# A change to a kernel

A Trainium2 kernel in Tile. Each change is traced through the code before it is run; then its result is given, and at the end why.

## The inputs

From the reference program:

~~~python
D_MODEL = 1024
BATCH = 1
SEQ = 128
DEPTH = 1
DEC_BATCH = 1
DEC_SEQ = 512
PAST_LEN = 256
GRID_W = 64
CHUNK = 128
N_RET_HEADS = 4
RET_DK = D_MODEL // 8
RET_DV = D_MODEL // 4
RET_QK = N_RET_HEADS * RET_DK
RET_V = N_RET_HEADS * RET_DV
N_SG_GROUPS = 4
SG_WIDTH = D_MODEL
SG_GROUP = SG_WIDTH // N_SG_GROUPS
D_FF = ((8 * D_MODEL // 3 + 127) // 128) * 128
N_MOD = 9
ROPE_THETA = 10000.0
EPS = 1e-6
IN_SIZES = (RET_QK, RET_QK, RET_V, RET_V, SG_WIDTH, SG_WIDTH, 2 * D_MODEL)
IN_WIDTH = sum(IN_SIZES)
IN_SPLITS = tuple(int(s) for s in np.cumsum(IN_SIZES)[:-1])
kernel_name = "hybrid_retention_gmlp_diffusion_step"
_first_inputs = setup_inputs
_narrow_inputs = setup_inputs
~~~

The reference program's inputs, by name, type and shape:

~~~text
x_prompt: float32 [1, 128, 1024]
x_sample: float32 [1, 512, 1024]
state_ret_fwd: float32 [1, 1, 4, 128, 256]
state_ret_bwd: float32 [1, 1, 4, 128, 256]
c: float32 [1, 1024]
c_ctx: float32 [1024]
w_ada: float32 [1, 1024, 9216]
b_ada: float32 [1, 9216]
g_norm: float32 [1, 6, 1024]
w_ffn1_in: float32 [1, 1024, 5632]
w_ffn1_out: float32 [1, 2816, 1024]
w_in: float32 [1, 1024, 7168]
ret_decay_logit: float32 [1, 2, 4]
g_ret: float32 [1, 1024]
w_ret_br: float32 [1, 1024, 1024]
g_sg: float32 [1, 1024]
b_sg: float32 [1, 1024]
w_sp: float32 [1, 4, 128, 128]
b_sp: float32 [1, 4, 128]
w_sg_br: float32 [1, 1024, 1024]
w_out: float32 [1, 1024, 1024]
w_ffn2_in: float32 [1, 1024, 5632]
w_ffn2_out: float32 [1, 2816, 1024]
~~~

## The kernel

This version passes the check below. Parts that the changes do not touch are left out, as marked.

~~~python
from collections import deque
from contextlib import ExitStack
import numpy as np
import concourse.bass as bass
import concourse.tile as tile
from concourse import mybir
from concourse._compat import with_exitstack
F32 = mybir.dt.float32
F32R = mybir.dt.float32r
I32 = mybir.dt.int32
BF16 = mybir.dt.bfloat16
AF = mybir.ActivationFunctionType
# ... lines 13 to 15 left out
KT = 8
T = 640
HT = T // 2
# ... lines 19 to 27 left out
NAHEAD = 5
# ... lines 29 to 31 left out
COLS = {"A": (0, NA), "B": (NA, T)}
GROUPS = {"A": ((0, NA, 0),), "B": ((NA, LAT, 0), (LAT, T, 1))}
@with_exitstack
def hybrid_kernel(ctx, tc, xT, wada, smalls, win1, wout1, wgrp, wmix, win2, wout2,
# ... lines 36 to 39 left out
    const = ctx.enter_context(tc.tile_pool(name="const", bufs=1))
    ring = ctx.enter_context(tc.tile_pool(name="ring", bufs=1))
    stat = ctx.enter_context(tc.tile_pool(name="stat", bufs=1))
    nrm = ctx.enter_context(tc.tile_pool(name="nrm", bufs=1))
    pm = ctx.enter_context(tc.tile_pool(name="pm", bufs=5, space=PSUM))
    px = ctx.enter_context(tc.tile_pool(name="px", bufs=3, space=PSUM))
    dram = ctx.enter_context(tc.tile_pool(name="dram", bufs=1, space=bass.MemoryType.DRAM))
    V, A, G, PE, SP = nc.vector, nc.scalar, nc.gpsimd, nc.tensor, nc.sync
# ... lines 48 to 50 left out
    def plain(ap, w, j, where=None):
        steps.append(("plain", len(src), w, j, where))
        last.append(len(steps) - 1)
        src.append((ap, w))
    def seven(apa, apb):
        for n in range(7):
            steps.append(("seven", len(src), n))
# ... lines 58 to 112 left out
                raw = ring.tile([P, KT * P], F32, tag="raw", name=f"raw{i}", bufs=RAW)
# ... lines 114 to 123 left out
    def ring_pair(name):
        owners.append([])
        return [ring.tile([P, KT * P], F32R, tag="w" + x, name=f"w{x}{name}", bufs=RING) for x in ("hi", "lo")]
    def half_slot(i, w):
# ... lines 128 to 132 left out
        owners[-1].append(i)
        return [x[:, o:o + w].rearrange("p (k j) -> p k j", j=P) for x in pair]
    S7 = {"add": (None, "V", "V", None, "V", None, "V"), "lo": ("V", "V", "V", "G", "V", "G", "V")}
    def do_add(i):
# ... lines 137 to 144 left out
        def add(dst, x, y):
            ENG[S7["add"][n]].tensor_tensor(dst, x, y, op=ALU.add)
# ... lines 147 to 149 left out
        elif n == 1:
            s = state["s1"] = add(state["sv"].tile([P, 512], F32, tag="s1", name=f"s1_{i}", bufs=1), a21, a22)
        elif n == 2:
            s = state["s2"] = add(state["sv"].tile([P, 512], F32, tag="s2", name=f"s2_{i}", bufs=1), state["s1"], a11)
# ... lines 154 to 159 left out
        else:
            s = add(a12, a12, state["s2"])
            del raws[r], raws[r + 1]
        parts_[i] = s.rearrange("p (k j) -> p k j", j=P)
    def do_hi(i):
# ... lines 165 to 167 left out
        else:
# ... lines 169 to 172 left out
            elif where is None:
                state["half"] = None
                hi, lo = map(view, ring_pair(i))
                owners[-1].append(i)
# ... lines 177 to 183 left out
    def do_lo(i, eng=None):
        kind, *_, n = steps[i]
        hi, lo = wts[i]
        eng = ENG[S7["lo"][n]] if kind == "seven" else eng or state["eng"] or (V if i % 2 else G)
# ... lines 188 to 222 left out
    def take(ahead=2, eng=None):
        i = state["use"]
        state["use"] += 1
        stream(i + 1 + ahead, eng)
        return wts.pop(i)
# ... lines 228 to 237 left out
    mods = const.tile([P, 2, 72], F32, name="mods")
# ... lines 239 to 248 left out
    F0 = stat.tile([P, KT, T], F32, name="F0")
    f1_cm = tc.tile_pool(name="pf1", bufs=1)
    F1 = f1_cm.__enter__().tile([P, KT, T], F32, name="F1")
# ... lines 252 to 258 left out
    HH = stat.tile([P, KT, T], F32R, name="HH")
    HL = stat.tile([P, KT, T], F32R, name="HL")
    xscr = dram.tile([P, KT, T], F32, name="xscr")
    gscr = dram.tile([2, KT, P, T], F32, name="gscr")
# ... lines 263 to 267 left out
        V.tensor_scalar(v, src, scale, EPS, op0=ALU.mult, op1=ALU.add)
# ... lines 269 to 274 left out
    def mm3(ps, w, h, ks, c0, c1, kk0=0, start=None, stop=None):
# ... lines 276 to 290 left out
    class Norm:
# ... lines 292 to 306 left out
        def add(self, sq, eng):
            if eng is PE:
                self.terms.append(sq)
            else:
                eng.tensor_tensor(self.acc, self.acc, sq, op=ALU.add)
        def colsum(self, cs=None):
# ... lines 313 to 315 left out
            self.R = cs
# ... lines 317 to 320 left out
        def rsqrt(self):
            nb = self.n // P
            self.rs = self.pool.tile([P, 4], F32, tag="rs", name=f"rs{self.tag}", bufs=2)[:, :nb]
            newton_rsqrt(self.pool, self.rs, self.R[:, 0:nb * P].rearrange("p (b j) -> p b j", j=P)[:, :, 0], 1.0 / 1024, self.tag)
        def spread(self):
            for b in range(self.n // P):
                PE.matmul(self.R[:, b * P:(b + 1) * P], lhsT=self.rs[:, b:b + 1].to_broadcast([P, P]), rhs=ident, start=True, stop=True)
    def ntmp(pool, n, name):
        return pool.tile([P, NA], F32, tag="ntmp", name=name, bufs=5)[:, :n]
    def h_pre(pool, part, R, X, k, si, mi, tag, act=False):
        c0, c1 = COLS[part]
        t = ntmp(pool, c1 - c0, f"ht{tag}{part}{k}")
        hf = ntmp(pool, c1 - c0, f"hf{tag}{part}{k}")
        V.tensor_tensor(t, X[:, k, c0:c1], R[:, :c1 - c0], op=ALU.mult)
        for g0, g1, g in GROUPS[part]:
            s, m = sv[:, g, si, k:k + 1], mods[:, g, mi * KT + k:mi * KT + k + 1]
            A.activation(HH[:, k, g0:g1], t[:, g0 - c0:g1 - c0], AF.Identity, bias=m, scale=s)
            if act:
                A.activation(hf[:, g0 - c0:g1 - c0], t[:, g0 - c0:g1 - c0], AF.Identity, bias=m, scale=s)
            else:
                V.tensor_scalar(hf[:, g0 - c0:g1 - c0], t[:, g0 - c0:g1 - c0], s, m, op0=ALU.mult, op1=ALU.add)
        return hf
    def h_post(part, hf, k, eng):
        c0, c1 = COLS[part]
        eng.tensor_tensor(HL[:, k, c0:c1], hf, r32(HH[:, k, c0:c1]), op=ALU.subtract)
    def x_tile(pool, part, R, X, Y, k, si, tag):
        c0, c1 = COLS[part]
        t = ntmp(pool, c1 - c0, f"xt{tag}{part}{k}")
        V.tensor_tensor(t, Y[:, k, c0:c1], R[:, :c1 - c0], op=ALU.mult)
        for g0, g1, g in GROUPS[part]:
            V.scalar_tensor_tensor(X[:, k, g0:g1], t[:, g0 - c0:g1 - c0], sv[:, g, si, k:k + 1], X[:, k, g0:g1],
                                   op0=ALU.mult, op1=ALU.add)
        return t
    adas = {"dma": 0, "use": 0}
    def ada_load(upto):
        while adas["dma"] < min(upto, 72):
            d = adas["dma"]
# ... lines 358 to 361 left out
            SP.dma_start(wa, wada[ADA[d]])
            adas[d] = wa
            adas["dma"] += 1
    def ada_lat(t):
        jk = pa.tile([P, 1024], BF16, tag="junk", name=f"junk{t}", bufs=1)
        V.tensor_tensor_reduce(out=jk, in0=adas[t], in1=cb[:, 0, :], scale=1.0, scalar=0.0,
                               op0=ALU.mult, op1=ALU.add, accum_out=mods[:, 0, ADA[t]:ADA[t] + 1])
    def ada_ctx(t):
        jk = pa.tile([P, 1024], BF16, tag="junk", name=f"junkc{t}", bufs=1)
        V.tensor_tensor_reduce(out=jk, in0=adas[t], in1=cb[:, 1, :], scale=1.0, scalar=0.0,
                               op0=ALU.mult, op1=ALU.add, accum_out=mods[:, 1, ADA[t]:ADA[t] + 1])
    def ada_step(n):
        for _ in range(n):
            t = adas["use"]
# ... lines 376 to 379 left out
            ada_ctx(t)
            adas["use"] += 1
            if t % 8 == 7:
                mod_done(ADA[t] // 8)
    ADA = [c * 8 + k for k in range(8) for c in (1, 0)] + list(range(16, 72))
    NORM_OF = {1: 0, 2: 1, 4: 2, 5: 3, 7: 4, 8: 5}
    def mod_first(k, g):
        m = mods[:, g, 0:16].rearrange("p (c k) -> p c k", c=2)[:, :, k]
        V.tensor_tensor(m, m, bada_s[:, 0:16].rearrange("p (c k) -> p c k", c=2)[:, :, k], op=ALU.add)
        V.scalar_tensor_tensor(sv[:, g, 0, k:k + 1], mods[:, g, 8 + k:9 + k], 1.0, gn[:, 0, k:k + 1], op0=ALU.add, op1=ALU.mult)
    def mod_done(c):
        V.tensor_tensor(mods[:, :, c * 8:c * 8 + 8], mods[:, :, c * 8:c * 8 + 8],
                        bada_s[:, c * 8:c * 8 + 8].unsqueeze(1).to_broadcast([P, 2, 8]), op=ALU.add)
        if c in NORM_OF:
            i = NORM_OF[c]
            gb = gn[:, i, :].unsqueeze(1).to_broadcast([P, 2, KT])
            src = mods[:, :, c * 8:c * 8 + 8]
# ... lines 397 to 400 left out
    class Boundary:
        def __init__(self, X, Y, SRC, kt, accumulate, si, sn, mn, tag, spill=None, out=None, pre=()):
            self.X, self.Y, self.SRC, self.kt, self.accumulate = X, Y, SRC, kt, accumulate
# ... lines 404 to 432 left out
        def op_e(self, p, m):
            c0, c1 = COLS[p]
            y, ps = self.Y[:, m, c0:c1], self.t.pop(("m" + p, m))
# ... lines 436 to 439 left out
        def op_q(self, p, m):
            c0, c1 = COLS[p]
            self.t["q" + p, m] = self.n1[p].square(self.Y[:, m, c0:c1])
# ... lines 443 to 452 left out
        def op_x(self, p, k):
            self.t["x" + p, k] = x_tile(nrm, p, self.n1[p].R, self.X, self.Y, k, self.si, self.tag)
# ... lines 455 to 459 left out
        def op_o(self, p, k=None, single=False):
# ... lines 461 to 463 left out
            else:
                k0 = k if single else k - 1
                SP.dma_start(self.out[:, k0:k + 1, c0:c1], self.X[:, k0:k + 1, c0:c1])
# ... lines 467 to 475 left out
        def op_h(self, p, k, eng):
            self.t["h" + p, k] = h_pre(nrm, p, self.n2[p].R, self.X, k, self.sn, self.mn, self.tag, eng is A)
        def op_l(self, p, k, eng):
            h_post(p, self.t.pop(("h" + p, k)), k, eng)
        def op_z(self, p, k):
            for g0, g1, g in GROUPS[p]:
                y = self.Y[:, k, g0:g1]
                A.activation(y, y, AF.Copy, scale=sv[:, g, self.si, k:k + 1])
        def op_r(self, p):
            c0, c1 = COLS[p]
            r = self.t["r" + p] = self.n1[p].acc
            A.copy(r, self.n1[p].R[:, :c1 - c0])
        def op_g(self, p, k, eng):
            c0, c1 = COLS[p]
            y = self.Y[:, k, c0:c1]
            eng.tensor_tensor(y, y, self.n1[p].R[:, :c1 - c0] if eng is V else self.t["r" + p], op=ALU.mult)
        def op_f(self, p, k, eng):
            x = self.X[:, k, slice(*COLS[p])]
            eng.tensor_tensor(x, x, self.Y[:, k, slice(*COLS[p])], op=ALU.add)
    ENG = {"V": V, "G": G, "A": A, "P": PE, "s": True}
    H = (HH, HL)
    nb = T - NA
    def psum(name):
        return pm.tile([P, 512], F32, tag="pm", name=name)
    def ffn(opener, Y, tag, lead, bgs, parts, defer=False):
# ... lines 501 to 507 left out
        def blockB(f, j, w, later=False, free=False):
            psB = (px if free else pm).tile([P, 512], F32, tag="px" if free else "pm", name=f"pB{tag}{f}")
            def one():
                mm3(psB[:, 0:nb], w[0], H, range(KT), NA, T)
            def two():
                mm3(psB[:, nb:2 * nb], w[1], H, range(KT), NA, T)
                evac(f, j, "B", psB[:, :nb], psB[:, nb:2 * nb])
# ... lines 515 to 519 left out
        for p, (f0, f1) in enumerate(parts):
# ... lines 521 to 531 left out
            while f < f1:
                pair = []
                for ab in "ab":
                    if lead:
                        pair.append(lead.pop(0))
                    else:
                        w, ps = take(), psum(f"p{ab}{tag}{f}")
                        mm3(ps[:, :NA], w, H, range(KT), 0, NA)
                        pair.append((w, ps))
# ... lines 541 to 549 left out
            if p < len(parts) - 1:
                for m in range(KT):
                    w = take()
                    for part in "AB":
# ... lines 554 to 556 left out
                        if p == 0:
                            A.copy(Y[:, m, c0:c1], ps[:, :c1 - c0])
                        else:
                            V.tensor_tensor(Y[:, m, c0:c1], Y[:, m, c0:c1], ps[:, :c1 - c0], op=ALU.add)
                    bgs(1)
        return f1 - f0, HID, deferred
    def right_forms(pool, h, TH, TL, tag):
# ... lines 564 to 567 left out
        def make(k):
# ... lines 569 to 574 left out
            def form(n, f, to, x, y, eng):
                def go():
# ... lines 577 to 584 left out
                    late.append(lambda: V.tensor_tensor(tl[n][:, k, :], t[to], r32(th[n][:, k, :]), op=ALU.subtract))
# ... lines 586 to 591 left out
        todo.append(lambda: late.popleft()())
        right = [(lambda k, n=n: (th[n][:, k, :], tl[n][:, k, :])) for n in range(4)]
        at = lambda kk, c: lambda k: (hh[:, kk + k, c * HT:(c + 1) * HT], hl[:, kk + k, c * HT:(c + 1) * HT])
        return [at(0, 0), right[0], right[1], at(q, 0), right[2], right[3], at(q, 1)], todo
    def pair7(name, forms, out):
        X, Yb, Z = {}, {}, {}
# ... lines 598 to 616 left out
        def q0():
            prod(0, X, "X", True)
            keep("p1")
        def q1():
            prod(1, Z, "Z", True)
        def q2():
            prod(2, X, "X", False)
            keep("u2")
        def q3():
            prod(3, Yb, "Y", True)
            out.c11(plus("p1", Yb[0]))
        def q4():
            prod(4, X, "X", False)
            keep("u3")
            out.c22(plus("u3", Z[0]))
        def q5():
            prod(5, X, "X", False)
            out.c21(X[0])
        def q6():
            prod(6, Z, "Z", False)
            out.c12(plus("u2", Z[0]))
        return q0, q1, q2, q3, q4, q5, q6
    def ffn7(HID, Y, tag, lead, open_forms, tasks, parts):
# ... lines 640 to 642 left out
        at = state["use"] - NE
# ... lines 644 to 658 left out
        def out_part(p, n):
# ... lines 660 to 665 left out
            def done(m, part, ps):
                y = Y[:, m, slice(*COLS[part])]
# ... lines 668 to 670 left out
                    V.tensor_tensor(y, y, ps, op=ALU.add)
                run_tasks(2)
            early = []
            def start(m):
                w = take7(at + m)
                early.extend((w, m, part, mul(w, m, part, range(n - 1))) for part in "AB")
            at = state["use"]
            state["use"] += KT
            start(0)
            yield
            start(1)
            for w, m, part, ps in early:
                done(m, part, mul(w, m, part, range(n - 1, n), ps))
            for m in range(2, KT):
                w = take7(at + m)
                for part in "AB":
                    done(m, part, mul(w, m, part, range(n)))
        f0, f1 = parts[0]
        pairs = list(zip(ws, pss))
        finish(lambda i: evac(i, "A", pss[2 * i][:, :NA], pss[2 * i + 1][:, :NA]))
        forms = close = None
        for j in range(f1 - f0):
            if j >= 2:
                while len(pairs) < 2 * j + 2:
                    i = state["use"]
                    state["use"] += 1
                    flow(i)
                    w, ps = wts[i], psum(f"p{tag}{j}{len(pairs) % 2}")
                    mm3(ps[:, :NA], w, H, range(KT), 0, NA)
                    pairs.append((w, ps))
                evac(j, "A", pairs[2 * j][1][:, :NA], pairs[2 * j + 1][1][:, :NA])
            psB = (px if j == 0 else pm).tile([P, 512], F32, tag="px" if j == 0 else "pm", name=f"pB{tag}{j}")
            for i in range(2):
                mm3(psB[:, i * nb:(i + 1) * nb], pairs[2 * j + i][0], H, range(KT), NA, T)
                run_tasks(2)
            evac(j, "B", psB[:, :nb], psB[:, nb:2 * nb])
            for i in range(2):
                del wts[at + 2 * j + i]
            if j < 3:
                flow(state["use"] - 1)
            if 2 * j + 2 == NE:
                forms, close = open_forms()
        for _ in out_part(0, f1 - f0):
            pass
        run_tasks(len(tasks))
        class Gated:
            def __init__(self, j):
                self.j = j
            def c11(self, s):
                A.activation(s, s, AF.Silu)
                self.s = s
            def c21(self, ps):
                V.scalar_tensor_tensor(self.s, ps, -1.0, self.s, op0=ALU.mult, op1=ALU.mult)
                put(self.j, 0, HT, self.s)
            def c22(self, s):
                self.b = s
            def c12(self, s):
                A.activation(s, s, AF.Silu)
                V.scalar_tensor_tensor(self.b, self.b, -1.0, s, op0=ALU.mult, op1=ALU.mult)
                put(self.j, HT, T, self.b)
        for p, (f0, f1) in enumerate(parts):
            if p == 0:
                continue
            held = ()
            for f in range(f0, f1):
                q = pair7(f"{tag}{f}", forms, Gated(f - f0))
                q[0]()
                for g in held:
                    g()
                for g in q[1:5]:
                    g()
                held = q[5:]
            out = out_part(p, f1 - f0) if p < len(parts) - 1 else iter(())
            next(out, None)
            for g in held:
                g()
            for _ in out:
                pass
        close()
        return f1 - f0
# ... lines 751 to 761 stand in the diff
        qA6 uA2V eA4 uA6G mA7 eA7 qA4 uA4G uA3G uA1G qA7 d0 uA7V cA nA G d1 sA xA2 xA3 xA0 xA5 G wB1 pA0 pA3 mB0
        yA3G mB1 mB4 eB1 xA1 pA5 pA1 pA2 xA4 eB0 xA6 xA7 pA6 qB0 pA4 yA5G yA2G yA1G eB4 yA6G pA7 yA7P wB3 wB5
        yA4P mB3 mB5 mB2 eB3 eB5 eB2 G qB4 qB3 qB2 qB1 qB5 uB3V uB5G uB2G uB4G CA NA mB6 eB6 V G qB6 uB6V SA
        hA0A mB7 uB1V eB7 lA0G qB7 uB7P hA1V lA1G hA2A lA2G cB nB k0:1 k0:2 k1:1 k1:2 sB k0:0 k2:2 k2:1 k1:0
        hA4A hA3A xB0"""
    B1B = """
        xB1 pB0 hA5A xB2 pB1 pB2 lA4G lA3G k2:0 k3:2 lA5G yB2G yB1G xB4 xB5 xB3 k4:2 K0:0 k3:1 K1:0 k4:1 k5:2
        k3:0 k5:1 k4:0 pB5 pB4 pB3 xB6 pB6 hA7A xB7 pB7 hA6V k5:0 yB7P yB5G yB3G yB4G yB6G lA7V lA6V CB k6:1
        k7:1 k6:2 NB E1 SB k6:0 k7:0 K0:1 hB0V hB1V hB2V k7:2 K0:2 lB0V E0 E2 lB1V lB2G hB3V hB4V lB3V lB4V hB6V
        hB5V lB5G lB6V hB7A lB7V K1:2 K1:1 k0:3 k1:3 k0:4 k1:4 k2:4 k2:3 k3:3 k3:4 k4:4 k4:3 k5:3 k6:3 k5:4 k7:3
        k6:4 k7:4 oA oB V V E3 E4"""
    B2A = """
        V G V wA0 mA0 mA1 mA2 wA3 G eA1 mA3 wA4 eA0 G eA3 qA0 qA3 qA1 mA5 mA6 mA4 eA2 G eA6 eA5 eA4 qA4 qA2 mA7
        qA6 qA5 eA7 uA1V uA2V uA5V wB0 qA7 uA6V uA4V uA3V uA7V cA mB0 nA wB1 sA mB1 eB0 G xA0 xA2 G xA1 xA7 xA4
        xA3 wB5 pA0 eB1 pA2 pA1 yA1G yA2G mB5 mB3 xA6 xA5 pA4 qB0 eB5 mB2 pA7 eB3 pA3 qB1 eB2 pA6 qB2 pA5 yA4G
        uB1G mB4 yA6P yA3V yA7V yA5V V G G qB3 CA uB2V NA uB3V mB6 SA eB6 eB4 qB4 hA0V qB5 hA1V lA0V uB4G mB7
        uB5G lA1G qB6 G eB7 hA2V qB7 hA4A k0:0 uB6V lA2V uB7V k0:1 k0:2 k0:3 k1:3 k0:4 cB hA3A k1:2 k1:0 k1:4
        hA5A nB sB k2:2 lA5V xB2 xB0 xB4 lA3G lA4G xB3 pB0 k3:2 k2:3 k2:0 pB4 pB2 hA6A xB1 pB3 pB1 yB4G k3:3
        k1:1 k2:4 k4:2 k0:5 k2:1 yB1P k3:1 k3:4 yB2G yB3G lA6G xB6 xB7 xB5 k5:2 k3:0 k4:0 k4:4 k4:3 k1:5 k5:3
        pB7 pB6 pB5 yB6V yB5V hA7V yB7G lA7G k6:2 k2:5 CB k6:3 k5:4 k4:1 NB k7:2 SB k5:0 k7:3 k6:4 k5:1 k3:5
        k4:5 k6:1 k6:0 k7:1 k7:0 k5:5 k6:5 k7:5 k7:4"""
    B2B = """
        hB1V hB7V hB0A hB2V hB3V hB4A lB2V lB3V lB0V hB5V lB7G lB1G hB6V lB6V lB4G E1 E0 lB5G"""
    B3 = """
        G V G V G G G V jA jB wA1 wA0 wA3 mA1 eA1 mA0 eA0 qA0 mA3 mA2 mA5 mA4 eA2 eA4 eA5 mA6 eA3 mA7 qA5 qA3 qA1 qA4 zA3 zA4 zA0 uA3V
        eA6 eA7 uA1G uA4G qA6 qA2 uA2G uA5V uA6V zA2 zA6 qA7 uA7V mB0 mB1 cA mB3 mB4 nA eB0 eB3 eB1 sA rA zA7
        qB0 zA1 qB1 mB2 mB5 mB6 eB4 gA4V fA4V gA3V fA3G gA2G fA2G gA6V fA6G uB1V gA7V fA7G gA0G fA0G eB2 eB5 qB3
        zA5 zB1 qB2 zB0 qB5 qB4 zB3 gA5V fA5V uB4V gA1G fA1G oA7 oA1 oA5 oA3 eB6 uB5V uB3V uB2V mB7 qB6 zB5 zB4
        eB7 uB6V qB7 uB7P cB zB7 zB6 zB2 nB sB rB gB4G gB0V gB1V fB0V oB0s fB4G oB4s gB3V gB2V fB1G oB1s fB2V
        oB2s gB7V fB3G oB3s gB5V fB7G gB6V fB5V oB5s oB7s fB6V oB6s"""
    def decays(pool, dst):
        e = pool.tile([P, 8], F32, name="lg_e")
        z = pool.tile([P, 8], F32, name="lg_z")
        z2 = pool.tile([P, 8], F32, name="lg_z2")
        acc = pool.tile([P, 8], F32, name="lg_acc")
        lg = pool.tile([P, 8], F32, name="lg")
        V.tensor_scalar(e, lgm, -1.0, None, op0=ALU.mult)
        V.tensor_tensor(e, e, lgm, op=ALU.min)
        A.activation(e, e, AF.Exp)
        yield
        V.tensor_scalar(z, e, 2.0, None, op0=ALU.add)
        V.reciprocal(z, z)
        V.tensor_tensor(z, z, e, op=ALU.mult)
        V.tensor_tensor(z2, z, z, op=ALU.mult)
        V.memset(acc, 1.0 / 19)
        for n in (17, 15, 13, 11, 9, 7, 5, 3, 1):
            V.tensor_tensor(acc, acc, z2, op=ALU.mult)
            V.tensor_scalar(acc, acc, 1.0 / n, None, op0=ALU.add)
            if n in (15, 9):
                yield
        V.tensor_tensor(acc, acc, z, op=ALU.mult)
        V.tensor_scalar(lg, lgm, 0.0, None, op0=ALU.min)
        V.scalar_tensor_tensor(lg, acc, -2.0, lg, op0=ALU.mult, op1=ALU.add)
        for h in range(NH):
            lf, lb = lg[:, h:h + 1], lg[:, NH + h:NH + h + 1]
            V.tensor_scalar(Dm[:, h, :], dst[:, 0, :], lf, None, op0=ALU.mult)
            V.scalar_tensor_tensor(Dm[:, h, :], dst[:, 1, :], lb, Dm[:, h, :], op0=ALU.mult, op1=ALU.add)
        yield
        A.activation(gC, lg, AF.Exp, scale=float(P))
        for h in range(NH):
            lf, lb = lg[:, h:h + 1], lg[:, NH + h:NH + h + 1]
            A.activation(Dm[:, h, :], Dm[:, h, :], AF.Exp)
            A.activation(Gfb[:, h, 0, :], dst[:, 2, :], AF.Exp, scale=lf)
            A.activation(Gfb[:, h, 1, :], dst[:, 3, :], AF.Exp, scale=lb)
            A.activation(kdv[:, h, 0:1], dv[:, 0:1], AF.Exp, scale=lf)
            A.activation(kdv[:, h, 1:2], dv[:, 1:2], AF.Exp, scale=lb)
        yield
        QS = float(P) ** -0.5
        for h in range(NH):
            V.tensor_tensor(Dm[:, h, :], Dm[:, h, :], ident, op=ALU.add)
            V.tensor_scalar(Dm[:, h, :], Dm[:, h, :], QS, None, op0=ALU.mult)
        V.tensor_scalar(Gfb, Gfb, QS, None, op0=ALU.mult)
    with ExitStack() as es:
        ada_cm = tc.tile_pool(name="ada", bufs=1, side="right")
        pa = ada_cm.__enter__()
        st_cm = tc.tile_pool(name="start", bufs=1)
        st = st_cm.__enter__()
        cb = pa.tile([P, 2, 1024], F32, name="cb")
        dst = pa.tile([P, 4, P], F32, name="dst")
        sums = st.tile([P, 1024], F32, name="sums")
        st_tiles = [st.tile([P, 1024], F32, name=f"st{i}") for i in range(NWA - WA - 2)]
        SP.dma_start(small, smalls)
        SP.dma_start(F0[:, 0:4, 0:NA], xT[:, 0:4, 0:NA])
        SP.dma_start(F0[:, 4:8, 0:NA], xT[:, 4:8, 0:NA])
        A.dma_start(cst, consts[:, 0:P + 4])
        nxA, nxB = (Norm(nrm, p, "x0" + p) for p in "AB")
        acc2 = ntmp(nrm, NA, "acc2")
        pes = [px.tile([P, 512], F32, tag="px", name=f"adaps{i}") for i in range(2)]
        hfs, ws1, ps1, cps = {}, [], [], []
        def pe_out(k):
            return pes[PEP.index(k) % 2][:, 0:192].rearrange("p (c g r) -> p c g r", c=2, g=2)
        def o_c(i):
            cps.append(psum(f"c{i}"))
            for j in range(4):
                c = cT[:, i // 2, i % 2 * 4 + j:i % 2 * 4 + j + 1]
                PE.matmul(cps[i][:, j * P:(j + 1) * P], lhsT=c.to_broadcast([P, P]), rhs=ident, start=True, stop=True)
        def o_s(i):
            A.activation(cb[:, i // 2, i % 2 * 512:i % 2 * 512 + 512], cps[i], AF.Copy)
        def o_q(k):
            x = F0[:, k, 0:NA]
            acc = (nxA.acc, acc2)[k % 2]
            if k < 2:
                A.activation(acc, x, AF.Square)
            else:
                sq = ntmp(nrm, NA, f"sqx0{k}")
                A.activation(sq, x, AF.Square)
                V.tensor_tensor(acc, acc, sq, op=ALU.add)
            if k == KT - 1:
                V.tensor_tensor(nxA.acc, nxA.acc, acc2, op=ALU.add)
        def o_d(x):
            if x == "x":
                SP.dma_start(F0[:, :, NA:T], xT[:, :, NA:T])
            elif x[0] == "w":
                load(int(x[1:]))
            else:
                ada_load(int(x))
        def o_T(t, n="48"):
            n = int(n)
            w = adas[t].rearrange("p (k j) -> p k j", k=KT)
            for kk in range(KT):
                PE.matmul(pe_out(t // 2)[:, t % 2, :, :n], lhsT=w[:, kk, :], rhs=cT[:, :, kk].unsqueeze(2).to_broadcast([P, 2, n]),
                          start=kk == 0, stop=kk == KT - 1)
        def o_m(k):
            if k not in PEP:
                return mod_first(k, 0)
            m = mods[:, :, 0:16].rearrange("p g (c k) -> p c g k", c=2)[:, :, :, k]
            b = bada_s[:, 0:16].rearrange("p (c k) -> p c k", c=2)[:, :, k]
# ... lines 889 to 896 stand in the diff
            hfs[KT + k] = h_pre(nrm, "B", nxB.R, F0, k, 0, 0, "f0", act)
        def o_N(n):
            a, b = sums, F1_tiles[2]
            if n < 2:
                A.activation((a, b)[n].rearrange("p (k t) -> p k t", k=4), F0[:, 4 * n:4 * n + 4, NA:T], AF.Square)
            else:
                V.tensor_tensor(a, a, b, op=ALU.add)
                V.tensor_tensor(a[:, :512], a[:, :512], a[:, 512:], op=ALU.add)
                V.tensor_tensor(nxB.acc, a[:, :256], a[:, 256:512], op=ALU.add)
        def o_k(k, us="01234"):
            for i in map(int, us):
                if len(ps1) == i:
# ... lines 909 to 924 stand in the diff
            "Y": lambda: (nxB.colsum(pes[1][:, 256:512]), nxB.rsqrt()), "Z": nxB.spread,
        }
        def run(script):
            for op in script.split():
                arg = op[1:].split(":")
                OPS[op[0]](*([] if not arg[0] else [arg[0] if op[0] == "d" else int(arg[0])]), *arg[1:])
        def finish(evac):
            evac(0)
            evac(1)
            run(START2)
            SP.dma_start(dst.rearrange("p n j -> p (n j)"), consts[:, P + 4:5 * P + 4])
            adas["use"] = 16
            state["cap"] = len(src)
        run(START1)
        cnt = {"n": 0}
        def bgs(kind):
            cnt["n"] += 1
            if cnt["n"] == 1:
                cnt["dec"] = decays(pa, dst)
            next(cnt["dec"], None)
            if kind == 0:
                ada_step(2)
            elif cnt["n"] % 4:
                ada_step(1)
        def open_hidden():
            st_cm.__exit__(None, None, None)
            p = es.enter_context(tc.tile_pool(name="ffn1", bufs=1, reuse_waits="tile"))
            return p, (p.tile([P, 6, T], F32R, name="hidh1"), p.tile([P, 6, T], F32R, name="hidl1"))
        kt, HID, deferred = ffn(open_hidden, F1, "f1", (ws1, ps1, finish), bgs, PARTS1, True)
        ada_step(72)
        ada_cm.__exit__(None, None, None)
        state["wx"] = es.enter_context(tc.tile_pool(name="wx1", bufs=1, side="right", reuse_waits="tile"))
        state["nwx"] = 2
        b1 = Boundary(F0, F1, HID, kt, True, 1, 2, 3, "n1", spill=xscr, pre=deferred)
        g0 = range(state["use"], state["use"] + 5)
        state["use"] += 5
        pg0, pg1 = {}, {}
        def o_k0(k, *cs):
            for c in cs:
                if c not in pg0:
                    pg0[c] = psum(f"pg0{c}")
                tok_mm(pg0[c], wts[g0[k // 2]], k, c)
        def o_k1(k, *cs):
            for c in cs:
                if c not in pg1:
                    pg1[c] = psum(f"pg1{c}")
                tok_mm(pg1[c], wts[g0[4]], k, c)
        b1.lead = {"k": o_k0, "K": o_k1}
        b1.run(B1A)
    bg = deque()
    def bgrun(n=1):
        for _ in range(n):
            if bg:
                bg.popleft()()
    mix_cm = tc.tile_pool(name="mix1", bufs=1, reuse_waits="tile")
    ph = mix_cm.__enter__()
    rp = ph.tile([P, 2, 4, 64], F32, name="rp")
    SP.dma_start(rp, rope)
    def head_evac(h):
        vs = {}
        def go(c, ps):
            if not vs:
                vs["qk"] = ph.tile([P, NCK, 256], F32, tag="qk", name=f"qk{h}", bufs=1)
            A.copy(vs["qk"][:, c, :], ps[:, :256])
            vh, vl = vs[c] = [ph.tile([P, 256], F32R, tag="v" + x, name=f"v{x}{h}{c}", bufs=8) for x in "hl"]
            A.copy(vh, ps[:, 256:])
            if h == 0:
                t = ntmp(nrm, 256, f"v{c}")
                A.copy(t, ps[:, 256:])
                G.tensor_tensor(vl, t, r32(vh), op=ALU.subtract)
            else:
                V.tensor_tensor(vl, ps[:, 256:], r32(vh), op=ALU.subtract)
        return vs, go
    def mm3v(ps, w, v, stop):
        for n, (a, b) in enumerate(((0, 0), (0, 1), (1, 0))):
            PE.matmul(ps, lhsT=w[a], rhs=v[b], start=n == 0, stop=stop and n == 2)
    def head_tasks(h, v):
        t = {}
        qkv = v["qk"]
        def s_rope():
# ... lines 1005 to 1018 left out
        def s_kd():
            hi, lo = t["kd"] = [ph.tile([P, NCK, 2, P], F32R, tag=f"kd{i}", name=f"kd{h}{i}", bufs=1) for i in range(2)]
            for d in range(2):
                A.activation(hi[:, :, d, :], qkv[:, :, 128:256], AF.Copy, scale=kdv[:, h, d:d + 1])
# ... lines 1023 to 1037 left out
        def s_sc(cs):
            def go():
# ... lines 1040 to 1050 left out
                G.tensor_tensor(lo, s, r32(hi), op=ALU.subtract)
            return go
        def s_st(pairs):
            def go():
                if "S" not in t:
                    t["S"] = ph.tile([P, 2, 3, 256], F32, tag="S", name=f"S{h}", bufs=1)
                S = t["S"]
# ... lines 1058 to 1060 left out
                for n, (d, c) in enumerate(pairs):
# ... lines 1062 to 1069 left out
                    prev = t["st"][:, d, :] if c == edge else S[:, d, c - 1 + d, :]
                    V.scalar_tensor_tensor(S[:, d, to - 1 + d, :], prev, gC[:, d * NH + h:d * NH + h + 1], pn, op0=ALU.mult, op1=ALU.add)
            return go
        def s_pv(cs):
            def go():
# ... lines 1075 to 1077 left out
                for n, c in enumerate(cs):
                    o = ps[:, n * 256:(n + 1) * 256]
                    mm3v(o, [x[:, c, :] for x in t["sT"]], v[c], c == 4)
                    if c < 4:
                        sf = t["st"][:, 0, :] if c == 0 else t["S"][:, 0, c - 1, :]
                        sb = t["st"][:, 1, :] if c == 3 else t["S"][:, 1, c, :]
# ... lines 1084 to 1112 left out
    ahead = {1: (wts[g0[4]], pg1)}
    rate = {"n": 1}
    def group(g, evac):
# ... lines 1116 to 1119 left out
        for u in range(4):
            w = w0 if u == 0 and w0 else take7() if g == 5 else take(eng=V)
# ... lines 1122 to 1128 left out
    for h in range(NH):
        vs, move = head_evac(h)
        if h == 0:
            b1.lead["E"] = lambda c: move(c, pg0[c])
            b1.run(B1B)
# ... lines 1134 to 1147 left out
    def close_heads():
# ... lines 1149 to 1152 left out
        tail["R"] = [pool.tile([P, KT * T], F32R, name=x) for x in ("R2", "R3")]
        tail["cm"] = tc.tile_pool(name="ft1", bufs=1, side="right", reuse_waits="tile")
        tail["forms"], todo = right_forms(tail["cm"].__enter__(), H, *tail["R"], "h")
# ... lines 1156 to 1160 left out
    bg.append(close_heads)
    group(5, vs_evac(1))
    def one(w, src, name, mid=None):
# ... lines 1164 to 1167 left out
        psB = pm.tile([P, 512], F32, tag="pm", name=name + "B")
        mm3(psB[:, :nb], w, src, range(KT), NA, T)
# ... lines 1170 to 1187 left out
    for m in range(KT - 4, KT):
        g1 = one(take7(), H, f"gr{m}", lambda: bgrun(4))
        for i, part in enumerate("AB"):
            c0, c1 = COLS[part]
            s = ntmp(nrm, c1 - c0, f"tg{m}{part}")
            A.activation(s, g1[i], AF.Sigmoid)
            stores.append((gscr[1, m, :, c0:c1], s))
# ... lines 1195 to 1201 left out
    forms, (R2, R3) = tail["forms"], tail["R"]
    Z = tuple(x.rearrange("p (k t) -> p k t", k=KT) for x in (R2, R3))
    held = []
# ... lines 1205 to 1216 left out
    halves = (slice(0, HT), slice(HT, T))
# ... lines 1218 to 1239 left out
    class Stored(Gate):
# ... lines 1241 to 1243 left out
        def then(self, m, h, d):
            bg.append(lambda: SP.dma_start(gscr[self.i, m, :, h], d))
    with tc.tile_pool(name="mix2", bufs=1, side="right", reuse_waits="tile") as ph:
# ... lines 1247 to 1255 left out
        class Gelu(Gate):
# ... lines 1257 to 1259 left out
            def dst(self, n, h, s):
                if n not in self.gu:
                    self.gu[n] = ph.tile([P, T], F32, tag="gu", name=f"gu{self.m + n}", bufs=2)
# ... lines 1263 to 1268 left out
        def sp_step(m, s):
# ... lines 1270 to 1272 left out
            for part, cs in (("A", (0, 1, 2)), ("B", (3, 4))):
# ... lines 1274 to 1282 left out
        bg.append(row_sums)
# ... lines 1284 to 1286 left out
    with tc.tile_pool(name="mix3", bufs=1, side="right", reuse_waits="tile") as ph:
        sevens([("gr0", Stored(0, 1))])
        gates = {}
        def tmp640(name):
            return ph.tile([P, T], F32, tag="t640", name=name, bufs=5)
# ... lines 1292 to 1308 left out
        for n in range(1, 7):
            last7[n]()
            bgrun()
            for m in {1: (0, 1), 2: (2, 3), 4: (4, 5), 5: (6, 7)}.get(n, ()):
                split(Z, m, VS[:, :, m * P:(m + 1) * P], G if m in (1, 3) else V)
        bgrun(len(bg))
        for m in range(KT):
            s1 = one(take7(), Z, f"sg{m}")
            for i, part in enumerate("AB"):
                c0, c1 = COLS[part]
                V.tensor_tensor(F1[:, m, c0:c1], gates[0, m][:, c0:c1], s1[i], op=ALU.mult)
            split(H, m, chunks(F0[:, m, :]))
# ... lines 1321 to 1323 left out
        for m in range(KT):
            r1 = one(take7(), H, f"rt{m}")
# ... lines 1326 to 1330 left out
            split(Z, m, chunks(s))
            reload(1, m + 2)
        state["hfree"] = True
    with ExitStack() as es:
# ... lines 1335 to 1337 left out
        SP.dma_start(F1[:, :, NA:T], xscr[:, :, NA:T])
        b2 = Boundary(F1, F0, Z, KT, False, 3, 4, 6, "n3", spill=xscr)
        first, ps2 = state["use"], []
        state["use"] += NAHEAD + 1
        def o_k2(k, *us):
            for i in us:
                if len(ps2) == i:
                    ps2.append(psum(f"pAf2_{i}") if i < NAHEAD else px.tile([P, 512], F32, tag="px", name=f"pAf2_{i}"))
                mm3(ps2[i][:, :NA], wts[first + i], H, [k], 0, NA, kk0=k, start=k == 0, stop=k == KT - 1)
        b2.lead = {"k": o_k2}
        b2.run(B2A)
        HID = tuple(R2[:, i * 4 * T:(i + 1) * 4 * T].rearrange("p (k t) -> p k t", k=4) for i in range(2))
        state["stop"] = len(steps)
        tasks = deque()
        def finish2(evac):
            b2.lead["E"] = evac
            b2.run(B2B)
            b2.run("oA oB")
            f1_cm.__exit__(None, None, None)
        def open_forms():
# ... lines 1358 to 1360 left out
            forms, todo = right_forms(fm, H, fm.tile([P, KT * T], F32R, name="TH2"), R3, "f")
# ... lines 1362 to 1365 left out
        X2 = fx.tile([P, KT, T], F32, name="X2")
        b3 = Boundary(X2, F0, HID, kt, True, 5, None, None, "n5", spill=xscr, out=yT)
        b3.run(B3)
def _layout(inp):
    def feat(a):
        return np.ascontiguousarray(a.reshape(-1, P).T)
# ... lines 1372 to 1376 left out
    d["xT"] = x.T.reshape(KT, P, T).transpose(1, 0, 2)
    direct = np.isin(np.arange(72), [c * 8 + k for k in PEP for c in (0, 1)])[:, None, None]
    d["wada"] = np.where(direct, mtile(inp["w_ada"][0]), inp["w_ada"][0].T.reshape(72, P, 1024))
    d["smalls"] = np.concatenate([
        inp["g_norm"][0].reshape(48, P).T, feat(inp["b_ada"][0]), feat(inp["g_ret"][0]),
# ... lines 1382 to 1415 left out
_OUTS = [(P, KT, T), (NH, P, 256), (NH, P, 256)]
def kernel(**inputs):
# ... lines 1418 to 1422 left out
    for name in _INS:
        a = host[name]
        arrays[f"in_{name}_dram"] = a
        args.append(nc.dram_tensor(f"in_{name}_dram", a.shape, mybir.dt.from_np(a.dtype), kind="ExternalInput").ap())
    for i, shape in enumerate(_OUTS):
        args.append(nc.dram_tensor(f"out_{i}_dram", shape, F32, kind="ExternalOutput").ap())
# ... lines 1429 to 1432 left out
    y = np.ascontiguousarray(yT.transpose(1, 0, 2).reshape(1024, T).T)
    return (np.ascontiguousarray(y[LAT:])[None], np.ascontiguousarray(y[:LAT])[None],
            nsf[None, None], nsb[None, None])
~~~

## The check

Each version is built for the chip and then run in the instruction-level simulator with its race detector on. The run must end, and the outputs must be finite and agree with the reference within bounds. A version can fail by a data race, a semaphore race, a deadlock, NaN or inf, wrong values, a read of memory that it has not written, or a refusal by the build. The simulator fills memory that was never written with NaN and refuses most reads of bytes that still belong to an earlier tile. Tile gives a tile its slot at its first write; tiles of one tag take their slots in the order in which the code first writes them, while other ready work may be reordered; a deadlock over slots is found when the kernel is built.

## Change 1, to the kernel above

~~~diff
--- before.py
+++ after.py
@@ -751,11 +751,10 @@
     WA = 2
     NWA = 12
     START1 = """
-        d2 i dw2 d4 c0 c1 c2 q0 dw5 q1 q2 q3 c3 q4 q5 q6 d12 s1 T0:4 T1:48 d10 q7 A dx s0 T2 R G V T3:32 m0 h0
-        m1 d3 s3 g0 H1 k0:0 V k0:1 dw1 g1 G k1:0 s2 T4:48 k0:2 V L6 L7 k1:1 m3 k1:2 h3 T5:8 k0:3 m2 k0:4 M7
-        T8:48 H2 T9:24 l2 M6 k1:3 m4 h4 N1 g3 d16 L10 L11 N0 l4 m5 H5 k1:4 L12 M10 k2 N2 S6 L13 k3 k4 m6 M11
-        T14:16 M12 S10 S7 S11 h6 M13 Y S13 T15:48 m7 Z h7 g5 b0 n5 b1 b2 S12 g6 n3 B0 b3 B1 g7 b4 B4 a5 B2 n6 C3
-        k5 b6 k6 b7 C6 k7 C7 B5"""
+        d2 i dw2 d4 c0 c1 c2 q0 dw5 q1 q2 q3 c3 q4 q5 q6 d12 s1 T0:4 T1:48 d10 q7 A dx s0 T2 R G V T3:32 m0 h0 m1 d3
+        s3 g0 H1 k0:0 V k0:1 dw1 g1 G k1:0 s2 T4:48 k0:2 V L6 L7 k1:1 m3 k1:2 h3 T5:8 k0:3 m2 k0:4 M7 T8:48 H2 T9:24
+        l2 M6 k1:3 m4 h4 N1 g3 d16 L10 L11 N0 l4 m5 H5 k1:4 L12 M10 k2 N2 L13 k3 k4 m6 M11 T14:16 M12 h6 M13 Y
+        T15:48 m7 Z h7 g5 b0 n5 b1 b2 g6 n3 B0 b3 B1 g7 b4 B4 a5 B2 n6 C3 k5 b6 k6 b7 C6 k7 C7 B5"""
     START2 = ""
     B1A = """
         V wA0 G mA0 G V eA0 wA2 qA0 V mA3 mA5 wA6 mA6 wA1 mA1 mA2 mA4 eA3 eA5 G eA6 qA5 uA5V eA2 eA1 qA3 qA2 qA1
@@ -889,8 +888,6 @@
             for c in range(2):
                 V.tensor_tensor(m[:, 1 - c], pe_out(k)[:, c, :, 0], b[:, 1 - c:2 - c].to_broadcast([P, 2]), op=ALU.add)
             V.scalar_tensor_tensor(sv[:, :, 0, k], m[:, 1], 1.0, gn[:, 0, k:k + 1].to_broadcast([P, 2]), op0=ALU.add, op1=ALU.mult)
-        def o_S(t):
-            A.activation(adas[t], adas[t], AF.Copy, accum_out=mods[:, 1, ADA[t]:ADA[t] + 1])
         def o_h(k, act=True):
             hfs[k] = h_pre(nrm, "A", nxA.R, F0, k, 0, 0, "f0", act)
         def o_b(k, act=False):
@@ -909,16 +906,16 @@
                     ps1.append(psum(f"pAf1_{i}"))
                 mm3(ps1[i][:, :NA], ws1[i], H, [k], 0, NA, kk0=k, start=k == 0, stop=k == KT - 1)
         OPS = {
-            "c": o_c, "s": o_s, "q": o_q, "d": lambda *xs: [o_d(x) for x in xs], "T": o_T, "m": o_m, "S": o_S, "h": o_h, "H": lambda k: o_h(k, False), "b": o_b, "a": lambda k: o_b(k, True), "N": o_N, "k": o_k,
+            "c": o_c, "s": o_s, "q": o_q, "d": lambda *xs: [o_d(x) for x in xs], "T": o_T, "m": o_m, "h": o_h, "H": lambda k: o_h(k, False), "b": o_b, "a": lambda k: o_b(k, True), "N": o_N, "k": o_k,
             "i": lambda: A.activation(cT, cT, AF.Silu),
             "V": lambda: ws1.append(take(0, V)),
-            "G": lambda: ws1.append(take(0, G)),
+            "G": lambda: ws1.append(take(0, V)),
             "L": ada_lat,
-            "M": lambda t: G.tensor_tensor(adas[t], adas[t], cb[:, 1, :], op=ALU.mult),
+            "M": ada_ctx,
             "X": ada_ctx,
             "l": lambda k: h_post("A", hfs[k], k, V),
-            "g": lambda k: h_post("A", hfs[k], k, G),
-            "B": lambda k: h_post("B", hfs[KT + k], k, G),
+            "g": lambda k: h_post("A", hfs[k], k, V),
+            "B": lambda k: h_post("B", hfs[KT + k], k, V),
             "C": lambda k: h_post("B", hfs[KT + k], k, V),
             "n": lambda k: mod_first(k, 1),
             "A": lambda: (nxA.colsum(), nxA.rsqrt()), "R": nxA.spread,
~~~

### Trace

1. The diff, hunk by hunk.
- `START1`: the tokens `S6 S10 S7 S11 S13 S12` are removed and the lines are rewrapped. The order of all other tokens is unchanged.
- `o_S` is removed. It was a ScalarE in-place Copy of `adas[t]` with `accum_out=mods[:, 1, ADA[t]]`.
- `OPS`: the `"S"` key is dropped.
- `"G"`: `take(0, G)` becomes `take(0, V)`, which changes the engine handed to `stream` and `do_lo`.
- `"M"`: the GpSimd in-place multiply of `adas[t]` by `cb[:, 1, :]` becomes `ada_ctx`, on VectorE. It reads `adas[t]` and `cb[:, 1, :]`, and writes a `junk` tile (pool `pa`, tag `junk`, `bufs=1`, [128, 1024] bf16) and one column of `mods[:, 1, :]`.
- `"g"`, `"B"`: `h_post` moves from GpSimd to VectorE. It writes `HL` and reads `hf` (tag `ntmp`, `bufs=5`) and `HH`.

2. Does a token remain without a key? `run` looks up `OPS[op[0]]`. No `S` token is left in the new `START1`, and `START2` is empty. `B1A`, `B2A` hold `SA`, `SB` and `G`, but they go to `b1.run` and `b2.run` of `Boundary`, not to this `run`. `M7` parses as `ada_ctx(7)`, one integer argument, matching `def ada_ctx(t)`.

3. Is the value in `mods[:, 1, ·]` the same? Before: M formed `adas[t] * cb[:, 1, :]` in place, and S summed it along the free axis into `mods[:, 1, ADA[t]]`. Now `tensor_tensor_reduce(in0=adas[t], in1=cb[:, 1, :], op0=mult, op1=add, scale=1.0, scalar=0.0, accum_out=mods[:, 1, ADA[t]:ADA[t] + 1])` gives the same sum in the same column. Does the bf16 `jk` spoil it? The Trainium skill, "VectorE: DVE Perf Modes", gives the compute as fp32 internally, and `accum_out` points into the F32 `mods`. `jk` is never read. The identical instruction fills column set 1 for t = 16 to 71 through `ada_step`, so its precision already feeds outputs that are within bounds.

4. Which t were summed, and which are now? Old S set: 6, 7, 10, 11, 12, 13. M set in the new script: `M7 M6 M10 M11 M12 M13`. The two sets are equal. With `ADA[2k] = 8 + k` and `ADA[2k+1] = k`:
- t = 6 gives column 11, t = 7 column 3 (k = 3).
- t = 10 gives column 13, t = 11 column 5 (k = 5).
- t = 12 gives column 14, t = 13 column 6 (k = 6).
The remaining k = 0, 1, 2, 4, 7 use `T` tokens (0 to 5, 8, 9, 14, 15), and `o_m` writes both groups for them from `pe_out(k)`. All 16 columns of group 1 have a writer.

5. Is each column written before its first read? The reader is `mod_first(k, 1)`, token `n`, which reads columns k and 8 + k. Script order: `M7`, `M6`, `M10`, `M11`, `M12`, `M13`, then `n5`, `n3`, `n6`. `n5` needs columns 5 and 13 (M11, M10), `n3` needs 3 and 11 (M7, M6), `n6` needs 6 and 14 (M13, M12). Every writer is traced earlier, and each column gets one write and then one bias add. The `b` tokens for k = 3, 5, 6 in view (`a5`, `b6`) come after `n5` and `n6`. No `b3`-type read precedes its `n`: the order is `n3 B0 b3`.

6. Are the inputs of `ada_ctx` written in time? `cb[:, 1, :]` comes from `s2` (columns 0 to 511) and `s3` (512 to 1023), both before `M7`. `d12` loads t up to 11 and `d16` up to 15; `d16` precedes `M12` and `M13`. These reads stand at the same script positions as the old M reads.

7. Does anything rely on the in-place product in `adas[t]`? Readers of `adas[t]` for these t are `L`, `M` and the removed `S`. Each L precedes its M (`L6 L7` before `M7 M6`; `L10 L11 L12 L13` before the matching M), and now M modifies nothing. `finish` sets `adas["use"] = 16`, so `ada_step` never returns to these tiles.

8. Which waits leave with `o_S`? GpSimd M to ScalarE S on `adas[t]`, and ScalarE S to VectorE `n` on `mods`. The new chain is VectorE write of `mods`, then VectorE read. The Trainium skill, "VectorE: DVE Perf Modes", warns that a same-engine read after write is not safe without a semaphore. Here `accum_out` is a declared operand on the tile `mods`, and Tile derives the wait from that access. The pair `ada_lat` then `mod_first(k, 0)` has the same form. For these t the last accessor of `adas[t]` becomes M instead of S, so later waits no longer include S.

9. Can the single `junk` slot deadlock? Write order: junk6, junk7, junkc7, junkc6, junk10, junk11, junk12, junkc10, junk13, junkc11, junkc12, junkc13, then the `ada_step` tiles. Each tile has one access, its own write, so it is free when that instruction ends. For its slot and its data, tile n + 1 waits only on tile n and on its inputs. The inputs are `cb` and `adas[t]`, whose loads are traced before. Loads 12 to 15 may wait for slots of earlier `adas` tiles; the slot choice in `ada_load` is left out. In the passing code the old S10, S7, S11 and M10, M11 came after `d16`. Those remaining late readers are a subset of the old ones, so likely no later junk write newly gates those loads beyond L, which already sat in the junk chain. Names `junkc6` to `junkc13` do not clash with `junkc16` onward. The tag adds no space.

10. Is `h_post` legal on VectorE? `eng.tensor_tensor(HL[...], hf, r32(HH[...]), op=subtract)` has all operands in SBUF, starting at partition 0, so both inputs start in one quadrant. Tokens `l2`, `l4`, `C3`, `C6`, `C7` issue this instruction on V with the F32R output. Coverage: A has g0, g1, l2, g3, l4, g5, g6, g7; B has B0 to B2, C3, B4, B5, C6, C7. That is unchanged.

11. Can the `ntmp` ring close a cycle on the VectorE queue? Allocation order and accessors of `t`, `hf`, `sq` are unchanged; only the engine of the last reader of `hf` differs. A slot shortage depends on which tiles are live in trace order. Late stretch: `h7` (t, hf7), with hf5 and hf6 live, then `g5` frees hf5, `b0` adds t and hf, `b1`, `b2` add more, `g6`, `B0` free. Is a count above five formed? After `b1`: hf6, hf7, hfB0, t, hfB1 make five. `b2` needs t in the slot freed by b1's t, then hf with four hf plus t live: it must wait for `g6`, traced one token later. `g6` now shares VectorE with b2's `tensor_scalar`. Its inputs (hf6, `HH[:, 6]`) were produced long before, and Tile may place ready work ahead of an instruction that waits for a slot. So `g6` is scheduled first and frees the slot. The same holds at `b3` and `b4`, where `B0`, `B1`, `g7` are ready.

12. `take(0, V)` in place of `take(0, G)`: `do_lo` picks `eng or state["eng"] or ...`, and token `V` already passes V. The body is left out; the printed line only selects the engine.

13. Weighing. No data, value or legality fault appears. The riskiest new access is `g6` on VectorE behind the slot wait of `b2`; it is closed by its inputs being ready since `h6`, with the scheduler free to reorder. Next is the `mods` read in `n5`, closed by `accum_out=mods[:, 1, ADA[t]:ADA[t] + 1]` in M10 and M11. A build-time deadlock over `ntmp` slots is the residual risk. The version is expected to pass.

Verdict before the run: it passes the check (chance of passing: 82 in 100).

### Result

The version deadlocked.

~~~text
DeadlockException: Deadlock detected!
Tile raw8_775 (needed by I-776, InstDMACopy from kernel.py::114) is waiting for a slot of tag 'raw' of pool 'ring' (bufs=3); all of that tag's slots are held by raw5_711, raw6_713, raw7_715.
Tile hff0B2_540 (needed by I-543, InstTensorScalarPtr from kernel.py::341) is waiting for a slot of tag 'ntmp' of pool 'nrm' (bufs=5); all of that tag's slots are held by hff0A6_480, hff0A7_518, hff0B0_524, hff0B1_533, htf0B2_539.
If the tiles on a line above must be live at the same time, raise bufs= for their tag or give some of them another tag.
  line 1426, in kernel: with tile.TileContext(nc) as tc:
~~~

## Trying a fix

The second line of the message is the root: the `V.tensor_scalar` of `b2` (I-543) needs a sixth `ntmp` slot for `hff0B2_540`. Holding the five are `hff0A6_480`, `hff0A7_518`, `hff0B0_524`, `hff0B1_533` and b2's own `htf0B2_539`. Step 11 makes this count, but trusts `g6` to overtake. The first of those five to be freed is hf6, by `g6`, traced after `b2`. Changing `"g"` to V put that release behind the waiting instruction on VectorE; GpSimd could issue it independently. The raw line (`raw8_775`, held by `raw5_711`, `raw6_713`, `raw7_715`) is likely a consequence of stalled VectorE work. A repair must trace the release before the allocation. Reordering keeps the move to VectorE; `g7` is advanced too, because `b3` also reaches five.

~~~diff
--- before.py
+++ after.py
@@ -755,5 +755,5 @@
         s3 g0 H1 k0:0 V k0:1 dw1 g1 G k1:0 s2 T4:48 k0:2 V L6 L7 k1:1 m3 k1:2 h3 T5:8 k0:3 m2 k0:4 M7 T8:48 H2 T9:24
         l2 M6 k1:3 m4 h4 N1 g3 d16 L10 L11 N0 l4 m5 H5 k1:4 L12 M10 k2 N2 L13 k3 k4 m6 M11 T14:16 M12 h6 M13 Y
-        T15:48 m7 Z h7 g5 b0 n5 b1 b2 g6 n3 B0 b3 B1 g7 b4 B4 a5 B2 n6 C3 k5 b6 k6 b7 C6 k7 C7 B5"""
+        T15:48 m7 Z h7 g5 b0 n5 g6 b1 g7 b2 n3 B0 b3 B1 b4 B4 a5 B2 n6 C3 k5 b6 k6 b7 C6 k7 C7 B5"""
     START2 = ""
     B1A = """
~~~

With `g6` before `b1` and `g7` before `b2`, every `b` or `a` token peaks at four live `ntmp` tiles, leaving one slot spare even if a release lags behind ScalarE. Inputs of `g6` and `g7` come from `h6` and `h7`, traced earlier, and no space is added. The remaining risk is that the raw line hides a second deadlock, from the `take` calls moved to VectorE, in lines left out; that seems less likely. Chance of passing: 83 in 100.

The patched version passed the check.

The run confirms that tracing `g6` and `g7` ahead of `b2` cures the deadlock, and that the `raw` line went with it; the patched version was not run on a chip. `h_post` stays on VectorE, and only two subtractions move earlier. Neither move was tested alone, and that of `g7` is not proven necessary. "A repair must trace the release before the allocation" is too strict: the message itself names a higher `bufs=` or another tag, neither of which was tried here. "every `b` or `a` token peaks at four" is false: `b6` peaks at three, so four is the maximum.

## Why change 1 failed

The rule: where VectorE issues its instructions in the written order (`tc.manual_schedule`), a VectorE write that waits for a slot cannot rely on a release traced later on VectorE. It is inferred from the failing build and the passing reorder; why the scheduler did not overtake is not printed. Before the change the order was the same, but `"g"` ran on GpSimd, off the blocked queue.

On a chip. The build stops while the instructions are being ordered, so no program exists and nothing reaches a chip.

The trace in hindsight. Step 11 counted the shortage correctly and named `g6`, then closed it wrongly: "Tile may place ready work ahead of an instruction that waits for a slot. So `g6` is scheduled first and frees the slot." That "may" was taken as a guarantee, and nothing printed shows `g6` overtaking. Step 13 repeated the assumption and ranked the deadlock as a "residual risk".

"The same holds at `b3` and `b4`" is also false. At `b3`, after `g6` and `B0`, the held tiles are hf7, hfB1 and hfB2, and `t` and `hf` make five, which fits. At `b4`, after `B1` and `g7`, the count is four. Only `b2` overflows. The patched version passed with no other line changed, so the run showed no second fault.

To carry over. When the last reader of a ring tile moves to another engine, count the tag's live tiles in trace order. Where the count exceeds `bufs`, every releasing read is traced later on the same engine as the waiting first write, and that engine issues in the written order (`tc.manual_schedule`), expect a deadlock at build rather than a reorder.
